# A change to a kernel

A Trainium2 kernel in Tile. Each change is traced through the code before it is run; then its result is given, and at the end why.

## The inputs

From the reference program:

~~~python
D_MODEL = 1024
BATCH = 1
SEQ = 256
DEPTH = 1
HG_HEADS = 4
HG_KDIM = 128
HG_VDIM = 128
HG_KWIDTH = HG_HEADS * HG_KDIM
HG_WIDTH = HG_HEADS * HG_VDIM
DA_HEADS = 4
DA_HEAD_DIM = 64
DA_WIDTH = DA_HEADS * 2 * DA_HEAD_DIM
MIX_WIDTH = HG_WIDTH + DA_WIDTH
IN_SIZES = (HG_KWIDTH, HG_KWIDTH, HG_WIDTH, HG_WIDTH, DA_WIDTH, DA_WIDTH, DA_WIDTH)
IN_WIDTH = sum(IN_SIZES)
D_FF = -(-8 * D_MODEL // (3 * 256)) * 256
CHUNK = 64
Q_BLOCK = 128
EPS = 1e-6
N_MOD = 6
GLA_HEADS = 4
GLA_DK = 128
GLA_DV = 256
GLA_QK = GLA_HEADS * GLA_DK
GLA_V = GLA_HEADS * GLA_DV
GLA_GATE_RANK = 16
GLA_GATE_TEMP = 16.0
RET_HEADS = 4
RET_DK = 256
RET_DV = 512
RET_QK = RET_HEADS * RET_DK
RET_V = RET_HEADS * RET_DV
ROPE_BASE = 10000.0
IN_SPLITS = (GLA_QK, GLA_QK, GLA_V, GLA_V, GLA_GATE_RANK, RET_QK, RET_QK, RET_V, RET_V, D_MODEL, D_MODEL)
D_IN = sum(IN_SPLITS)
N_GROUPS = 4
EXPERTS_PER_GROUP = 8
N_EXPERTS = N_GROUPS * EXPERTS_PER_GROUP
TOP_K_IN_GROUP = 2
EXPERT_HIDDEN = 512
def setup_inputs(seed=0):
    out = dict(first_inputs(seed))
    for name, value in second_inputs(seed + 1).items():
        if name != "x":
            out[name + "_2"] = value
    return out
def setup_inputs(seed=0):
    import zlib
    import numpy as np
    out = dict(_drawn_inputs(seed))
    spreads = {}
    factors = {'hgrn_gnorm_w': 3.169,
     'diff_lambda_k1': 5.668,
     'diff_lambda_q2': 5.68,
     'diff_subln_w': 7.13,
     'norm2_w': 5.772,
     'gla_norm_w_2': 11.398,
     'ret_norm_w_2': 11.847,
     'router_group_b_2': 9.086,
     'norm_ffn_w_2': 3.438,
     'router_expert_b_2': 8.0}
    for name, (base, spread) in spreads.items():
        noise = np.random.default_rng([zlib.crc32(name.encode()), seed]).standard_normal(out[name].shape)
        drawn = base * np.exp(spread * noise) if base else spread * noise
        out[name] = __import__('jax').numpy.asarray(drawn.astype(out[name].dtype))
    for name, factor in factors.items():
        out[name] = (out[name] * factor).astype(out[name].dtype)
    return out
~~~

## The kernel

This version passes the check below. Parts that the changes do not touch are left out, as marked.

~~~python
from contextlib import ExitStack
import concourse.bass as bass
import concourse.tile as tile
from concourse import mybir
from concourse._compat import with_exitstack
F32 = mybir.dt.float32
F32R = mybir.dt.float32r
I32 = mybir.dt.int32
AF = mybir.ActivationFunctionType
ALU = mybir.AluOpType
AX = mybir.AxisListType
PSUM = bass.MemoryType.PSUM
EPS = 1e-6
D = 1024
# ... lines 15 to 17 left out
NE = 32
NR = 4
NST = 7
# ... lines 21 to 23 left out
PIECES = ((0, 512), (512, 256), (768, 256))
# ... lines 25 to 40 left out
def _constants():
# ... lines 42 to 46 left out
    for n, m in enumerate(LEVELS):
# ... lines 48 to 53 left out
    for b, heads in enumerate(((0, 1, 2, 3), (0, 1, 2, 3))):
# ... lines 55 to 70 left out
def rows(a):
    return a.rearrange("t (p c) -> t p c", c=8)
def perm(a):
    return a.rearrange("t (c p) -> t p c", c=8)
# ... lines 75 to 83 left out
class Net:
    def __init__(self, ctx, tc, t, out, cap=64):
# ... lines 86 to 89 left out
        self.ps = ent(tc.tile_pool(name="ps", bufs=8, space=PSUM))
        self.st = ent(tc.tile_pool(name="st", bufs=NST))
    def psum(self):
        return self.ps.tile([128, 512], F32, name="acc")[:, :]
    def w4(self, dt=F32, n=1024):
        return self.p4.tile([128, n], dt, name="w4", tag="w4")[:, :]
# ... lines 96 to 103 left out
    def load(self, view, c, n):
        t = self.st.tile([128, 2048], F32, name="stage", tag="stage")
# ... lines 106 to 126 left out
    def push(self, st, shape, parts, cb=None, rot=False, now=False, low=None):
        nc = self.nc
        n = shape[0] * shape[1]
        src, pat, kw = st, "p (a b) -> p a b", dict(a=shape[0])
        if rot:
            src, pat, kw = st.rearrange("p c (e two) -> p c two e", two=2), "p (a b c) -> p a b c", dict(a=shape[0], b=2)
# ... lines 133 to 145 left out
    def step(self):
# ... lines 147 to 149 left out
        for i, part in enumerate(u.parts):
            part(u.h, u.l)
# ... lines 152 to 155 left out
        if u.cb and not u.now:
            self.late.append(u.cb)
# ... lines 158 to 162 left out
    def run_late(self):
        late, self.late = self.late, []
        for f in late:
# ... lines 166 to 184 left out
        while (self.main or self.bg) if g is None else (g is self.main or g in self.bg):
            self.pump(1 + len(self.bg))
            self.run_late()
    def part_b(self, h, l, x, c0, nk, f, o, first, last):
        nc = self.nc
        for c in range(nk):
            ws = slice(c * 256 + f * 128, c * 256 + (f + 1) * 128)
            nc.tensor.matmul(o, h[:, ws], x.h[c0 + c], start=first and c == 0, stop=False)
            nc.tensor.matmul(o, h[:, ws], x.l[c0 + c], start=False, stop=False)
            nc.tensor.matmul(o, l[:, ws], x.h[c0 + c], start=False, stop=last and c == nk - 1)
    def part_a(self, p, h, l, x, c0, j0, n, tiles=(0, 1)):
        nc = self.nc
        for j in range(j0, j0 + n):
            c = c0 + j
# ... lines 199 to 204 left out
    def proj_b(self, w, col, ncol, x, cb, rot=False, name=None, start=None):
        for u in range(ncol // 256):
            p = []
            def part(f, p=p, u=u):
                def run(h, l):
                    if start and not u + f:
                        start()
                    if not f:
                        p.append(self.psum())
                    self.part_b(h, l, x, 0, 8, f, p[0][:, f * 256:(f + 1) * 256], True, True)
                return run
            self.push(self.load_b(w, col + 256 * u), (8, 256), [part(0), part(1)],
                      lambda u=u, p=p: (cb(u, p.pop()), u + 1 == ncol // 256 and self.ready.add(name)), rot)
    def proj_a(self, w, col, x, cb, name=None):
        p = []
        def part(c0, j0):
            def run(h, l):
                if not c0 + j0:
                    p.extend([self.psum(), self.psum()])
                self.part_a(p, h, l, x, c0, j0, 2)
            return run
# ... lines 226 to 229 left out
        for c0 in (0, 4):
            self.push(self.load_a(w, c0 * 128, col), (4, 512), [part(c0, 0), part(c0, 2)], done if c0 else None, now=True)
    def rows_a(self, w, nk, x, cb, start=None, before=None, ahead=None, mid=None):
        nc = self.nc
        p = []
        def block(c, j, h, l, ts, qs):
# ... lines 236 to 238 left out
            for t in ts:
                xh, xl = x.h[c][:, t * 128:(t + 1) * 128], x.l[c][:, t * 128:(t + 1) * 128]
                s = [slice(j * 1024 + q * 512, j * 1024 + (q + 1) * 512) for q in range(2)]
# ... lines 242 to 246 left out
        for g in range(0, nk, 2):
            parts = [lambda h, l, c=g + j, j=j: block(c, j, h, l, (0, 1), (0, 1)) for j in range(2)]
            st = self.load(w[g * 128:(g + 2) * 128, :].rearrange("(c p) n -> p c n", p=128), 2, 1024)
            self.push(st, (2, 1024), parts if g + 4 < nk else [])
# ... lines 251 to 259 left out
        held, self.queue = self.queue, []
        ahead and ahead()
        for t in range(2):
            for q in range(2):
                for i, u in enumerate(held):
# ... lines 265 to 275 left out
    def square_half(self, h, junk, ss, q):
        s = slice(q * 512, (q + 1) * 512)
        self.nc.scalar.activation(junk[:, s], h[:, s], AF.Square, accum_out=ss[:, q:q + 1])
    def mean_square(self, junk, src, ss, k):
        self.nc.scalar.activation(junk, src, AF.Square, scale=D ** -0.5, accum_out=ss[:, k:k + 1])
# ... lines 281 to 289 left out
    def mean_eps(self, ss):
# ... lines 291 to 293 left out
        nc.vector.tensor_scalar(v, v, 1.0 / D, EPS, op0=ALU.mult, op1=ALU.add)
# ... lines 295 to 299 left out
    def row_rstd(self, h, junk):
        ss = self.sm(2)
        for q in range(2):
            self.square_half(h, junk, ss, q)
        return self.inv_sqrt(self.mean_eps(ss))
# ... lines 305 to 307 left out
    def norm_tr(self, ps, xn, t):
        for c in range(8):
            i = c % 2
            self.nc.tensor.transpose(ps[c // 2][:, i * 256 + t * 128:i * 256 + (t + 1) * 128],
                                     xn[:, c * 128:(c + 1) * 128], self.ident)
    def norm_cols(self, ps, x, scale, shift=None, c0=0, c1=8):
        nc = self.nc
        for c in range(c0, c1, 2):
# ... lines 316 to 330 left out
    def bcast_row(self, ap, n, dt=F32):
        return bass.AP(tensor=ap.tensor, offset=ap.offset, ap=[[0, 128], [1, n]])
    def load_rows(self, eng, rows):
        rt, r0, c0 = self.w2()[:, :128], 0, sum(r for r, _ in self.col.values())
        for name, o, r in rows:
# ... lines 336 to 341 left out
            self.col[name + str(o) if o else name] = (r, c0 + r0)
            r0 += r
        return rt, c0, r0
    def columns(self, rows):
        nc = self.nc
        rt, c0, r = rows
        p = self.psum()
        nc.tensor.transpose(p[:, :r], rt[:r, :], self.ident[:r, :r])
        nc.vector.tensor_copy(self.cols[:, c0:c0 + r], p[:, :r])
    def c(self, name, i=0, n=1):
        c0 = self.col[name][1] + i
        return self.cols[:, c0:c0 + n]
    def start(self):
# ... lines 355 to 363 left out
        self.ident = cst[:, C_ID:C_ID + 128]
# ... lines 365 to 393 left out
        ps = [self.psum() for _ in range(4)]
# ... lines 395 to 399 left out
        self.acc = [self.open_banks()]
        for i, p in enumerate(ps):
            (nc.vector.tensor_copy if i % 2 else nc.scalar.copy)(tr[i], p)
# ... lines 403 to 406 left out
        ps = [self.psum(), self.psum()]
# ... lines 408 to 410 left out
    def load_ada01(self, n):
        return [self.load_b(self.t["w_ada"][0], part * 1024 + n * 256) for part in (1, 0)]
    def mm_ada01(self, sts):
        p = self.psum()
        for k, st in enumerate(sts):
            for c in range(8):
                j = c % 4
                self.nc.tensor.matmul(p[32 * j:32 * (j + 1), k * 256:(k + 1) * 256], self.spad[:, c, :], st[:, c, :],
# ... lines 419 to 424 left out
    def fin_ada01(self, m, n):
        nc, q = self.nc, self.psum()
        self.fin_ada(q, 0, m)
        s = slice(2 * n, 2 * n + 2)
# ... lines 429 to 431 left out
    def mm_ada(self, sts):
        nc = self.nc
        p = self.psum()
        for k, st in enumerate(sts):
            for j in range(4):
                nc.tensor.matmul(p[32 * j:32 * (j + 1), :], self.spad[:, 4 * k + j, :], st[:, j, :],
# ... lines 438 to 443 left out
    def fin_ada(self, q, o, *ms):
        for n, m in enumerate(ms):
            for i in range(4):
                self.nc.tensor.matmul(q[:, o + n * 4 + i:o + n * 4 + i + 1], m[:, i * 128:(i + 1) * 128], self.ones[:, 0:1], start=True, stop=True)
    def gate_tile(self, part):
        g = self.w4b(int(part == 5))
        a = self.t["b_ada"]
        self.nc.sync.dma_start(g, bass.AP(tensor=a.tensor, offset=a.offset + part * 1024, ap=[[0, 128], [1, 1024]]))
        self.modn[part] = g
    def ada(self, part):
        nc, t = self.nc, self.t
        if part in (2, 5):
            self.gate_tile(part)
        def mm(n):
            return self.mm_ada([self.load_a(t["w_ada"][0], k * 512, part * 1024 + n * 512) for k in range(2)])
        def fin(m):
            q = self.psum()
            if part in (2, 5):
# ... lines 462 to 465 left out
        def add(n, q):
            if part in (2, 5):
                g = self.modn[part][:, n * 512:(n + 1) * 512]
                nc.vector.tensor_add(g, g, q)
            else:
                nc.vector.tensor_add(self.modc[:, part - 1, n * 4:(n + 1) * 4], q[:, :4],
                                     self.c("b_ada3072", (part - 3) * 8 + n * 4, 4))
# ... lines 473 to 483 left out
        q = fin(m)
        yield
        add(1, q)
    def decay_scores(self, q, k, b, es, out):
        nc = self.nc
        f = lambda a, n: a.rearrange("p (b i) -> p b i", i=n)
        at = [self.w2() for _ in range(2)]
        out += at
        for a in at:
            nc.gpsimd.memset(a, 0.0)
# ... lines 494 to 500 stand in the diff
        def expo(d, m):
            for x, sign in zip(halves(d, m), (-es, es)):
                nc.scalar.activation(x, x, AF.Exp, scale=sign)
        def factors(d, m):
            lo, hi = halves(d, m)
            nc.vector.tensor_mul(lo, lo, f(k, 2 * m)[:, :, :m])
            nc.vector.tensor_mul(hi, hi, f(q, 2 * m)[:, :, m:])
        ds = {}
        def ahead(n):
            lv = lambda i: LEVELS[i] if 0 <= i < len(LEVELS) else 0
            if lv(n + 1):
                factors(ds[n + 1], lv(n + 1))
            if lv(n + 2):
                expo(ds[n + 2], lv(n + 2))
            if lv(n + 3):
# ... lines 516 to 522 stand in the diff
        yield
        nc.scalar.activation(gk, gk, AF.Exp, scale=-es)
        nc.vector.tensor_mul(gq, gq, q)
        ahead(-3)
        yield
        nc.vector.tensor_mul(gk, gk, k)
        sx = self.w2()
        g3 = lambda a, h, c: a[:, h * 256 + c * 64:h * 256 + (c + 1) * 64]
        for h in range(4):
            nc.vector.tensor_scalar(sx[:, h * 64:(h + 1) * 64], g3(gk, h, 0), eb[:, h * 4 + 1:h * 4 + 2], None, op0=ALU.mult)
            nc.vector.tensor_scalar(sx[:, 256 + h * 64:256 + (h + 1) * 64], g3(gq, h, 3), eb[:, h * 4 + 2:h * 4 + 3], None, op0=ALU.mult)
# ... lines 534 to 538 left out
        for i in range(2):
            for h in range(4):
                nc.tensor.matmul(p2[0:64, i * 256 + h * 64:i * 256 + (h + 1) * 64], g3(gk, h, 2 * i), g3(gq, h, 2 * i + 1), start=True, stop=True)
        for h in range(4):
            for c, qs in enumerate((g3(gq, h, 2), sx[:, 256 + h * 64:256 + (h + 1) * 64])):
                for half, ks in enumerate((sx[:, h * 64:(h + 1) * 64], g3(gk, h, 1))):
                    nc.tensor.matmul(px[half * 64:(half + 1) * 64, h * 128 + c * 64:h * 128 + (c + 1) * 64], ks, qs,
                                     start=True, stop=True, tile_position=(0, 64 * half))
        del gk, gq, sx
# ... lines 548 to 557 left out
        for n, m in enumerate(LEVELS):
# ... lines 559 to 579 left out
            def done(m=m, mask=mask, ps=ps):
                for i in range(2):
                    if m:
                        o4 = at[i].rearrange("p (h b i) -> p h b i", h=4, i=2 * m)[:, :, :, m:]
                        p4 = ps[0][:, i * 256:(i + 1) * 256].rearrange("p (h b i) -> p h b i", h=4, i=m)
                        m4 = mask.rearrange("p (b i) -> p b i", i=m)[:, None, :, :].to_broadcast([128, 4, 64 // m, m])
                    else:
                        o4, p4, m4 = f(at[i], 128), f(ps[i], 128), mask[:, None, :].to_broadcast([128, 4, 128])
# ... lines 588 to 596 left out
    def apply_scores(self, at, atx, i, h, o, v):
        nc = self.nc
        s = slice(h * 128, (h + 1) * 128)
# ... lines 600 to 602 left out
    def squares(self, ps, nh):
# ... lines 604 to 606 left out
        for b, p in enumerate(ps):
# ... lines 608 to 611 left out
    def gate(self, ps, nh, r, gate):
# ... lines 613 to 616 left out
        for b, p in enumerate(ps):
            y = self.w2()
            if gate is None:
                nc.vector.tensor_mul(y.rearrange("p (h v) -> p h v", h=per), p.rearrange("p (h v) -> p h v", h=per),
                                     r[:, b * per:(b + 1) * per, None].to_broadcast([128, per, dv]))
            else:
                for h in range(per):
                    s = slice(h * dv, (h + 1) * dv)
                    nc.vector.scalar_tensor_tensor(y[:, s], p[:, s], r[:, b * per + h:b * per + h + 1], gate(b)[:, s],
# ... lines 626 to 628 left out
    def tr(self, y):
        p = self.psum()
        for j in range(y.shape[1] // 128):
            self.nc.tensor.transpose(p[:, j * 128:(j + 1) * 128], y[:, j * 128:(j + 1) * 128], self.ident)
        return p
    def to_xt(self, p, w, dst, c0, i):
# ... lines 635 to 637 left out
        hi, lo = [v(a)[:, :, i * 128:(i + 1) * 128] for a in (dst.h4[c0 // 4], dst.l4[c0 // 4])]
        if n <= 2:
            for j in range(n):
                e = slice(j, 4, n)
# ... lines 642 to 644 left out
        else:
            u = v(self.w2())
            nc.vector.tensor_mul(u, v(p), w[:, :, None].to_broadcast([128, 4, 128]))
            self.split_x(hi, lo, u)
    def first(self):
# ... lines 650 to 659 left out
        loads = [lambda i=i, m=m: nc.sync.dma_start(lv[:, i, :], t[m])
                 for i, m in enumerate(("diff_lambda_q1", "diff_lambda_q2", "diff_lambda_k1", "diff_lambda_k2"))]
        rows = self.load_rows(loads, [
            ("hgrn_lb_logits", 0, 8), ("b_ada", 3072, 16), ("norm2_w", 0, 8), ("hgrn_gnorm_w", 0, 1),
            ("diff_subln_w", 0, 1), ("norm_mix_w_2", 0, 8), ("gla_gk_bias_2", 0, 4), ("gla_norm_w_2", 0, 2),
            ("ret_norm_w_2", 0, 16), ("norm_ffn_w_2", 0, 8), ("norm_final_w_2", 0, 8)])
# ... lines 666 to 669 left out
        def vectors(rows):
            self.columns(rows)
# ... lines 672 to 700 left out
        def hgrn():
# ... lines 702 to 725 left out
            ys = [self.gate([os[i]], 4, r[i], lambda b_, i=i: g[:, i * 512:(i + 1) * 512])[0] for i in range(2)]
# ... lines 727 to 736 left out
        def attention():
            yield from self.need("aq", "ak")
            def weights(n, i, heads):
# ... lines 740 to 744 left out
                for m in range(2):
                    for j, hd in enumerate(heads):
                        r = slice(m * 64, (m + 1) * 64)
# ... lines 748 to 773 left out
            for n, (i, heads) in enumerate(groups):
# ... lines 775 to 814 left out
            for i in range(2):
                nc.vector.tensor_mul(r[i], r[i], r0[i])
                ys.append(self.gate([os[i]], 4, r[i], None)[0])
# ... lines 818 to 823 left out
        def adas():
            for part in (2, 3, 4):
                yield from self.ada(part)
                yield
        def on_f(i, p):
            s = slice(i * 512, (i + 1) * 512)
            nc.scalar.activation(f[:, s], p, AF.Sigmoid)
            for j in range(2):
                hd = 2 * i + j
                s = slice(hd * 256, (hd + 1) * 256)
# ... lines 834 to 836 left out
        acc, tr = self.acc, self.tr_x
        cols = lambda n: self.norm_cols(tr, u, lambda k_: self.a1[:, k_:k_ + 1], lambda k_: self.modc[:, 0, k_:k_ + 1], 2 * n, 2 * n + 2)
        def quarter(qr, n, st, between=None):
            col, cb, name = cbs[n]
            def part(f0):
                def run(wh, wl):
                    if f0 and between:
                        between()
                    if len(acc) <= n:
                        acc.append(self.open_banks())
                    for pairs in (((wh, u.h), (wh, u.l)), ((wl, u.h),)):
                        for f_ in (f0, f0 + 1):
                            o = acc[n][f_ // 2][:, (f_ % 2) * 256:(f_ % 2 + 1) * 256]
                            for c in range(2):
                                ws, kc = slice(c * 512 + f_ * 128, c * 512 + (f_ + 1) * 128), qr * 2 + c
                                for wt, x in pairs:
                                    nc.tensor.matmul(o, wt[:, ws], x[kc], start=False, stop=wt is wl and kc == 7 and f_ % 2 == 1)
                return run
            def done():
                for i in range(2):
                    cb(i, acc[n].pop(0))
                self.ready.add(name)
            self.push(st, (2, 512), [part(0), part(2)], done if qr == 3 else None)
        def quarter_load(qr, n):
            st = self.load(w[qr * 256:(qr + 1) * 256, cbs[n][0]:cbs[n][0] + 512].rearrange("(c p) n -> p c n", p=128), 2, 512)
            two()
            return st
        self.rates = (0,)
        vec = vectors(rows)
# ... lines 866 to 873 left out
        for qr in range(4):
            for n in range(3):
                st = quarter_load(qr, n)
# ... lines 877 to 886 left out
                quarter(qr, n, st, (lambda qr=qr: rest[qr + 1]()) if n == 2 and qr < 3 else None)
# ... lines 888 to 915 left out
        def gate_0():
            ps = []
            def part(f, low):
                def run(wh, wl):
                    if not low:
                        ps.append(self.psum()[:, :256])
                    for c in range(8):
                        ws = slice(c * 256 + f * 128, c * 256 + (f + 1) * 128)
                        for w_, x in ((wh, u2.l),) if low else ((wh, u2.h), (wl, u2.h)):
                            nc.tensor.matmul(ps[f], w_[:, ws], x[c], start=not low and not c and w_ is wh, stop=low and c == 7)
                return run
# ... lines 927 to 931 left out
            self.push(self.load_b(t["w_ffn_gate"][0], 0), (8, 256), [part(f, low) for low in (False, True) for f in range(2)], done, low=nc.gpsimd)
# ... lines 933 to 942 left out
        gate = lambda g0: self.proj_b(t["w_ffn_gate"][0], g0, 256, u2, on_g(g0))
        up = lambda g0: self.proj_b(t["w_ffn_up"][0], g0, 256, u2, on_u(g0))
        def add_gated(i, q_, p, part):
            s = slice(q_ * 512, (q_ + 1) * 512)
            y = self.w2()
            nc.vector.tensor_mul(y, p, self.modn[part][:, s])
# ... lines 949 to 954 left out
        def turn(i):
# ... lines 956 to 964 left out
            part = lambda a, b: a[b // 4].rearrange("p (c t) -> p c t", c=4)[:, :, i * 128:(i + 1) * 128]
# ... lines 966 to 974 left out
            nc.scalar.activation(part(u2.h4, 4), us[1], AF.Copy)
            for b in (0, 4):
                (nc.vector if i else nc.gpsimd).tensor_sub(part(u2.l4, b), us[b // 4], part(u2.h4, b).bitcast(F32))
        def after_mix(i, q_, p):
# ... lines 979 to 981 left out
            for k in range(n):
                o = slice(k * 512 // n, (k + 1) * 512 // n)
                s = slice(q_ * 512 + o.start, q_ * 512 + o.stop)
# ... lines 985 to 1009 left out
        for g0 in range(0, DFF, 256):
            if g0:
                gate(g0)
            up(g0)
        fw = self.w4b(0)
        nc.sync.dma_start(fw, self.bcast_row(t["final_norm_w"], D))
# ... lines 1016 to 1040 left out
        def mean_squares(i, q_):
            s = slice(q_ * 512, (q_ + 1) * 512)
# ... lines 1043 to 1049 left out
        def start():
            fwn.append(self.w4())
            nc.sync.dma_start(fwn[0], self.bcast_row(t["norm_mix_w_2"], D))
            nc.gpsimd.tensor_mul(fwn[0], fwn[0], fw)
        def after_ff(i, q_, p):
# ... lines 1055 to 1061 left out
            for k in range(n):
                o = slice(k * w, (k + 1) * w)
                s = slice(q_ * 512 + o.start, q_ * 512 + o.stop)
# ... lines 1065 to 1078 left out
            s = slice(q_ * 512, (q_ + 1) * 512)
            y = self.x1[i]
            nc.gpsimd.tensor_mul(y[:, s], h[i][:, s], fw[:, s])
# ... lines 1082 to 1088 left out
        for i in range(2):
# ... lines 1090 to 1092 left out
            nc.vector.scalar_tensor_tensor(v2[:, 1:2], v2[:, 1:2], 1.0 / D, v2[:, 0:1], op0=ALU.mult, op1=ALU.add)
# ... lines 1094 to 1096 left out
    def rope(self):
# ... lines 1098 to 1100 left out
        nc.sync.dma_start(pi_, self.bcast_row(t["positions_2"], 256))
# ... lines 1102 to 1115 left out
        for i, off in enumerate((0.25, 0.0)):
# ... lines 1117 to 1130 left out
    def lead_load(self):
        nc, w = self.nc, self.t["w_in_2"][0]
        t = self.st.tile([128, 2048], F32, name="stage", tag="stage").rearrange("p (c n) -> p c n", c=8)
        for f, col in enumerate((3072, 0)):
# ... lines 1135 to 1142 left out
    def second(self):
# ... lines 1144 to 1156 left out
        def gla():
# ... lines 1158 to 1181 left out
            for i in range(2):
# ... lines 1183 to 1191 left out
                ys = self.gate(os, 4, r, lambda b_, i=i: gg[i][:, b_ * 512:(b_ + 1) * 512])
# ... lines 1193 to 1215 left out
        def on_lead():
            dg = self.w2()[:, :256]
            for i in range(2):
                nc.vector.tensor_scalar(dg[:, i * 128:(i + 1) * 128], self.ident, r1[i], None, op0=ALU.mult)
# ... lines 1220 to 1239 left out
        def part_k(wh, wl):
            pk.append(self.psum())
            for c in range(8):
                ws = slice(c * 128, (c + 1) * 128)
                for n, (wt, x) in enumerate(((wh, u.h), (wh, u.l), (wl, u.h))):
# ... lines 1245 to 1258 left out
        nc.vector.tensor_mul(self.trig, self.trig, rb[:, None, :].to_broadcast([128, 2, 256]))
        cosb = self.trig[:, 0:1, :].to_broadcast([128, 2, 256])
        sinb = self.trig[:, 1:2, :].to_broadcast([128, 2, 256])
        for n, base in enumerate((3088, 4112)):
# ... lines 1263 to 1275 left out
        def branch_gate(m):
            def cb(i, p):
                o = m[i // 2][:, (i % 2) * 512:(i % 2 + 1) * 512]
                nc.vector.tensor_mul(o.rearrange("p (e t) -> p e t", e=2), p.rearrange("p (e t) -> p e t", e=2),
                                     rb[:, None, :].to_broadcast([128, 2, 256]))
# ... lines 1281 to 1352 left out
        for g in range(4):
            ps = []
            def part(j, f, ps=ps, g=g):
                def run(wh, wl):
                    if not g + j + f:
                        self.drain()
                    if not j + f:
                        ps.extend([self.psum(), self.psum()])
                    self.part_b(wh, wl, rt, 8 * j, 8, f, ps[f][:, :256], j == 0, j == 1)
                return run
            def done(g=g, ps=ps):
                for f in range(2):
                    c = 2 * g + f
                    s = slice((c % 4) * 256, (c % 4 + 1) * 256)
# ... lines 1367 to 1370 left out
            for j in range(2):
                self.push(self.load_b(wr[1024 * j:1024 * (j + 1), :], 256 * g), (8, 256), [part(j, 0), part(j, 1)], done if j else None)
# ... lines 1373 to 1377 left out
        nc.sync.dma_start(br[:, 0:4], self.bcast_row(t["router_group_b_2"], 4))
        nc.sync.dma_start(br[:, 4:36], self.bcast_row(t["router_expert_b_2"], 32))
        def before():
            self.wr = self.w4()[:, :512].rearrange("p (c n) -> p c n", c=8)
            nc.gpsimd.memset(self.wr[:, :, 36:], 0.0)
            nc.vector.tensor_mul(self.wr[:, :, :36], wr[:, :, :36], self.c("norm_ffn_w_2", 0, 8)[:, :, None].to_broadcast([128, 8, 36]))
            self.swap()
            self.load_ahead(NFW)
            self.fw = self.w4()
            nc.sync.dma_start(self.fw, self.bcast_row(t["norm_ffn_w_2"], D))
# ... lines 1388 to 1390 left out
        self.r3, self.uh, self.ul, self.lp = [], [None, None], [None, None], [None, None]
# ... lines 1392 to 1398 left out
        def add_h(i, q_, p):
            n = 2 if i and q_ else 1
            for k in range(n):
                o = slice(k * 512 // n, (k + 1) * 512 // n)
                s = slice(q_ * 512 + o.start, q_ * 512 + o.stop)
# ... lines 1404 to 1407 left out
            if q_:
# ... lines 1409 to 1412 left out
                self.r3.append(self.inv_sqrt(self.mean_of(ss[i], 2 + i)))
# ... lines 1414 to 1416 left out
    def tr_0(self, i):
        if i:
            self.hf = self.w4()
            self.nc.gpsimd.tensor_mul(self.hf[:, :512], self.h[1][:, :512], self.fw[:, :512])
# ... lines 1421 to 1423 left out
        self.nc.scalar.copy(self.ht[i][:, :512], p)
        yield
        self.logits(i, 0, 4)
    def tr_1(self, i):
# ... lines 1428 to 1430 left out
        self.nc.scalar.copy(self.ht[i][:, 768:], p[1][:, :256])
        yield
        self.logits(i, 4, 8)
    def logits(self, i, c0, c1):
        nc = self.nc
        if not c0:
            self.lp[i] = self.psum()
        p = self.lp[i]
        for c in range(c0, c1):
# ... lines 1440 to 1442 left out
    def choose(self, i):
        nc, V, tl = self.nc, self.nc.vector, self.tl
        rev4, rev32 = self.cst[:, C_REV:C_REV + 4], self.cst[:, C_REV + 4:C_REV + 36]
        g4 = lambda a: a.rearrange("p (g e) -> p g e", g=4)
        lg = tl(36)
        V.scalar_tensor_tensor(lg, self.lp[i][:, :36], self.r3[i], self.br, op0=ALU.mult, op1=ALU.add)
        yield
        gl, el = lg[:, :4], lg[:, 4:]
        m, nm, f, e4, pen = tl(1), tl(1), tl(1), tl(4), tl(4)
# ... lines 1452 to 1457 left out
        gs = self.gs[i] = tl(1)
        nc.scalar.activation(tl(4), gl, AF.Exp, bias=nm, accum_out=gs)
# ... lines 1460 to 1462 left out
        em, e1, o1, em2, e2 = tl(32), tl(32), tl(32), tl(32), tl(32)
        V.scalar_tensor_tensor(g4(em), pen[:, :, None].to_broadcast([128, 4, 8]), 1e30, g4(el), op0=ALU.mult, op1=ALU.add)
        yield
        v1, f1, v2, f2 = tl(1), tl(1), tl(1), tl(1)
# ... lines 1467 to 1484 left out
    def place_of(self, i):
        nc, V = self.nc, self.nc.vector
        away = self.tl(32)
# ... lines 1488 to 1493 left out
        self.spread(self.sp[:, i, :], i, 0)
        ex, v1, v2 = self.tl(1), *self.o[i][3:]
        nc.scalar.activation(ex, v1, AF.Exp, scale=-1.0, bias=v2)
        self.ex[i] = ex
    def gates_of(self, i):
        V, tl = self.nc.vector, self.tl
        o1, e2, f2 = self.o[i][:3]
        w1, w2, o2 = tl(1), tl(1), tl(32)
# ... lines 1502 to 1507 left out
        late = self.late[:, i, :]
        V.tensor_scalar(late, self.rank[i], float(self.cap), None, op0=ALU.is_ge)
        V.tensor_mul(late, late, self.G[i])
# ... lines 1511 to 1513 left out
        if i:
            nc.tensor.matmul(p[:, :32], self.ones, self.M[0], start=True, stop=False)
        nc.tensor.matmul(p[:, :32], tri, self.M[i], start=not i, stop=True)
        self.rank[i] = p[:, :32]
        return p
    def route_0(self, i):
        nc, V = self.nc, self.nc.vector
        scr, used = self.w4(), [0]
        def tl(n):
            used[0] += n
# ... lines 1524 to 1530 stand in the diff
        yield next(t)
        next(t)
        V.scalar_tensor_tensor(perm(x), rows(self.h[0]), self.r3[0], rows(self.fw), op0=ALU.mult, op1=ALU.mult)
        yield
        next(t, 0)
# ... lines 1536 to 1541 stand in the diff
        for n, _ in enumerate(g):
            if n % 5 == 4:
                yield
        while not self.last:
            yield
        self.ranks(0)
        yield
        self.rt = self.w4(F32R)
        self.sp = self.rt[:, :512].rearrange("p (i s) -> p i s", i=2)
        for _ in self.place_of(0):
            pass
    def route_1(self, i):
        nc, V, x, hf = self.nc, self.nc.vector, self.x[1], self.hf
        nc.gpsimd.tensor_mul(hf[:, 512:], self.h[1][:, 512:], self.fw[:, 512:])
# ... lines 1556 to 1558 left out
        next(t, 0)
        self.xg = [self.w4().rearrange("p (c s) -> p c s", c=4) for _ in range(2)]
        while len(self.side) > 1:
            yield
        d0 = self.dispatch(0)
        g = self.choose(1)
        next(g), next(g)
        uh, ul = self.uh[1], self.ul[1] = self.w4(F32R), self.w4(F32R)
        next(d0)
        for q in range(2):
            k, s = slice(q * 4, (q + 1) * 4), slice(q * 512, (q + 1) * 512)
# ... lines 1570 to 1575 stand in the diff
        for _ in d0:
            pass
        for _ in self.place_of(1):
            pass
        p = self.psum()
        for i in range(2):
            nc.tensor.matmul(p[:, :32], self.ones, self.M[i], start=not i, stop=i == 1)
        for _ in self.dispatch(1):
            pass
        for i in range(2):
# ... lines 1586 to 1590 left out
    def dispatch(self, i):
        nc = self.nc
        ps = []
        for c in range(0, 8, 2):
            p = self.psum()
            for j in range(2):
                s = slice((c + j) * 128, (c + j + 1) * 128)
                nc.tensor.matmul(p[:, j * 256:(j + 1) * 256], self.uh[i][:, s], self.sp[:, i, :], start=True, stop=False)
                nc.tensor.matmul(p[:, j * 256:(j + 1) * 256], self.ul[i][:, s], self.sp[:, i, :], start=False, stop=True)
            ps.append(p)
        yield
        for c in range(0, 8, 2):
# ... lines 1603 to 1606 left out
            else:
                nc.scalar.copy(o, p)
    def spread(self, o, i, e0):
        self.nc.vector.tensor_tensor(o.rearrange("p (e s) -> p e s", e=NR),
                                     self.cst[:, C_IOTA:C_IOTA + 64][:, None, :].to_broadcast([128, NR, 64]),
                                     self.place[i][:, e0:e0 + NR, None].to_broadcast([128, NR, 64]), op=ALU.is_equal)
    def tiles_e(self):
        def columns(kind, e, c0, n, split=False):
            w = self.weights(kind, e)
            yield self.load_tile(w[0][:, :, c0:c0 + n], 4, n)
            m = 2 if split else 4
            for c in range(0, 4, m):
                yield self.load_tile(w[1][:, c:c + m, c0:c0 + n], m, n)
# ... lines 1620 to 1625 left out
        for e in range(0, NE - 4, 2):
            for kind in ("gate", "up", "down"):
                yield from whole(kind, e)
        yield from whole("gate", NE - 4)
        yield from whole("up", NE - 4)
        yield from whole("gate", NE - 2)
        yield from columns("down", NE - 4, 0, 512)
        yield from whole("up", NE - 2)
        yield from columns("down", NE - 4, 512, 512)
        for c0, n in PIECES:
            yield from columns("down", NE - 2, c0, n, c0 + n == D)
# ... lines 1637 to 1645 left out
    def slot(self):
# ... lines 1647 to 1649 left out
        return (self.st, "stage") if kind == "S" else (self.early, f"early{n}") if kind == "E" else (self.st2, f"late{n}")
# ... lines 1651 to 1663 left out
    def slots_of(self, e0):
        nc, dsp = self.nc, self.sp
        if e0:
            for i in range(2):
                self.spread(dsp[:, i, :], i, e0)
        for i in range(2):
            nc.vector.tensor_mul(self.dg[:, i, :].rearrange("p (e s) -> p e s", e=NR),
                                 dsp[:, i, :].rearrange("p (e s) -> p e s", e=NR).bitcast(F32),
                                 self.G[i][:, e0:e0 + NR, None].to_broadcast([128, NR, 64]))
    def turn_slots(self):
        nc, p = self.nc, self.psum()
        for pr in range(2):
            for i in range(2):
                nc.tensor.transpose(p[:, pr * 256 + i * 128:pr * 256 + (i + 1) * 128], self.dg[:, i, pr * 128:(pr + 1) * 128], self.ident)
# ... lines 1678 to 1681 left out
    def fetch(self):
        nc, dsp = self.nc, self.sp
        for c in range(0, 8, 2):
            p = self.psum()
            for j in range(2):
                s = slice((c + j) * 128, (c + j + 1) * 128)
                for n, (src, i) in enumerate(((self.uh, 0), (self.ul, 0), (self.uh, 1), (self.ul, 1))):
                    nc.tensor.matmul(p[:, j * 256:(j + 1) * 256], src[i][:, s], dsp[:, i, :], start=n == 0, stop=n == 3)
            (nc.scalar.copy if c % 4 else nc.vector.tensor_copy)(self.xg[c // 4][:, c % 4:c % 4 + 2, :], p.rearrange("p (c s) -> p c s", c=2))
# ... lines 1691 to 1694 left out
    def combine(self, os, pr, y, s=slice(None), start=False, stop=False):
# ... lines 1696 to 1699 left out
    def pairs(self, y):
# ... lines 1701 to 1705 left out
        before, first = None, True
# ... lines 1707 to 1712 left out
        for rd in range(NE // NR - 1):
            for pr in range(2):
                self.hidden(self.xg, pr, hid)
                add(0)
                if pr:
                    add(1)
                self.hidden_rows(hid)
                if not pr:
                    add(1)
                    g = self.turn_slots()
# ... lines 1723 to 1728 stand in the diff
                    self.down(p, hid, [lambda c, w=w: w(c)[:, q * 512:(q + 1) * 512] for w in ws])
                    self.weigh(ys[q], p, g[:, pr:pr + 1])
                before = pr
                if rd == JOIN_ROUND and pr == 0:
                    for i in range(2):
# ... lines 1734 to 1739 stand in the diff
        ps = []
        for n in range(2):
            o = self.psum()
            ws = self.pair_e(8)
            for c in range(8):
                for j in range(2):
                    s0 = (2 * pr + j) * 64
                    nc.tensor.matmul(o[64 * j:64 * (j + 1), :], xg[c // 4][:, c % 4, s0:s0 + 64], ws[j](c),
                                     start=c == 0, stop=c == 7, tile_position=(0, 64 * j))
            ps.append(o)
# ... lines 1750 to 1755 left out
    def hidden_rows(self, hid):
        p = self.psum()
        h4 = hid.rearrange("s (p c) -> s c p", c=4)
        for c in range(4):
            self.nc.tensor.transpose(p[:, c * 128:(c + 1) * 128], h4[:, c, :], self.ident)
        self.nc.scalar.copy(hid, p)
# ... lines 1762 to 1766 left out
    def norm_weights(self):
        nc = self.nc
        self.fin_w, diag = self.w4(), self.w4()
        for c in range(8):
            nc.vector.tensor_scalar(diag[:, c * 128:(c + 1) * 128], self.ident, self.c("norm_final_w_2", c), None, op0=ALU.mult)
        def spread(q):
            p = self.psum()
            nc.tensor.matmul(p, self.ones, diag[:, q * 512:(q + 1) * 512], start=True, stop=True)
            nc.scalar.copy(self.fin_w[:, q * 512:(q + 1) * 512], p)
        return spread
    def part(self, y):
        nc = self.nc
        (_, _), (_, w1), (c2, w2) = PIECES
        last = self.w4()
        for i in range(2):
            nc.vector.tensor_copy(last[:, i * w2:(i + 1) * w2], y[i][1][:, w1:])
        def join():
            self.acc = [[y[i][0], y[i][1][:, :w1], self.psum()[:, :w2]] for i in range(2)]
            for i in range(2):
                nc.tensor.matmul(self.acc[i][2], self.ident, last[:, i * w2:(i + 1) * w2], start=True, stop=False, skip_group_check=True)
        return join
    def finish(self, y, last):
        nc, h = self.nc, self.h
        c2 = PIECES[2][0]
        hid = [self.gh[:, 512:], self.gh[:, :512]]
        self.hidden(self.xg, 0, hid[0])
# ... lines 1793 to 1799 stand in the diff
            self.weigh(t, p, gate[:, pr:pr + 1])
            return t
        p1, w1, y1 = {}, {}, {}
        def products(n, chunks=(0, 1, 2, 3)):
            c0, w = PIECES[n]
            if not chunks[0]:
                p1[n] = self.psum()[:, :w]
                t = [[self.tile_e()] for _ in range(2)]
                if n == 2:
                    t[1].append(self.tile_e())
                w1[n] = [lambda c, a=a: a[c * len(a) // 4][:, c % (4 // len(a)), :] for a in t]
# ... lines 1811 to 1813 left out
        def combine(pr, n, t, s=slice(None)):
            self.combine([self.acc[0][n], self.acc[1][n]], pr, t, s, stop=pr == 1)
        def squares(n):
            c0, w = PIECES[n]
            s = slice(c0, c0 + w)
            for i in range(2):
                nc.scalar.activation(hid[0][:, :w], self.acc[i][n], AF.Square, scale=D ** -0.5, accum_out=ss[i][:, n:n + 1])
                if n < 2:
                    nc.vector.tensor_mul(o[i][:, s], self.acc[i][n], self.fin_w[:, s])
        def half(q):
            p = self.psum()
            self.down(p, hid[0], [lambda c, w=w: w[:, c, :] for w in [self.tile_e() for _ in range(2)]])
            t = weigh(0, p, 512)
            def add():
                for n in ((1, 2) if q else (0,)):
                    c0, w = PIECES[n]
                    combine(0, n, t, slice(c0 - q * 512, c0 - q * 512 + w))
            return add
# ... lines 1832 to 1839 stand in the diff
        self.hidden_rows(hid[1])
        add = half(1)
        o = [self.w4(), self.w4()]
        products(0)
        add()
        products(1)
        combine(1, 0, y1[0])
        squares(0)
        products(2, (0, 1))
        products(2, (2, 3))
# ... lines 1850 to 1852 left out
            nc.vector.tensor_scalar(ss[i][:, 3:], ss[i][:, 0:1], ss[i][:, 1:2], EPS, op0=ALU.add, op1=ALU.add)
        combine(1, 2, y1[2])
        squares(2)
        r = []
        for i in range(2):
            v = self.sm(1)
            nc.vector.tensor_add(v, ss[i][:, 2:3], ss[i][:, 3:])
            r.append(self.inv_sqrt(v))
        for i in range(2):
            nc.scalar.activation(o[i][:, :512], o[i][:, :512], AF.Copy, scale=r[i])
# ... lines 1863 to 1883 stand in the diff
                for name, k in (("expert_w_gate_2", 8), ("expert_w_up_2", 8), ("expert_w_down_2", 4)):
                    w[name] = []
                    for half in range(2):
                        x = self.st.tile([128, 2048], F32, name="ovw", tag="stage")
                        nc.sync.dma_start(x.rearrange("p (c n) -> p c n", c=k // 2),
                                          t[name][0, bass.ds(e, 1)].rearrange("o (p c) n -> p (o c) n", c=k)[:, half * k // 2:(half + 1) * k // 2, :])
                        w[name].append(x)
                wd = w["expert_w_down_2"]
                gate = self.sm(2)
                nc.vector.tensor_copy(gate, self.late[:, :, bass.ds(e, 1)].rearrange("p i o -> p (i o)"))
                hid = self.w4().rearrange("p (f s) -> p f s", f=4)
                for f in range(4):
                    both = self.psum()
                    pg, pu = both[:, :256], both[:, 256:]
                    for p, name in ((pg, "expert_w_gate_2"), (pu, "expert_w_up_2")):
                        for c in range(8):
                            w4 = w[name][c // 4].rearrange("p (c m f) -> p c f m", c=4, f=4)
                            nc.tensor.matmul(p, w4[:, c % 4, f, :], ut[c // 4][:, c % 4, :], start=c == 0, stop=c == 7)
                    nc.scalar.activation(hid[:, f, :], pg, AF.Silu)
                    nc.vector.tensor_mul(hid[:, f, :], hid[:, f, :], pu)
                for i in range(2):
                    for q in range(2):
                        p = self.psum()
                        for f in range(4):
                            nc.tensor.matmul(p, hid[:, f, i * 128:(i + 1) * 128], wd[f // 2][:, (f % 2) * 1024 + q * 512:(f % 2) * 1024 + (q + 1) * 512],
                                             start=f == 0, stop=f == 3)
                        s = slice(q * 512, (q + 1) * 512)
                        nc.vector.scalar_tensor_tensor(h[i][:, s], p, gate[:, i:i + 1], h[i][:, s], op0=ALU.mult, op1=ALU.add)
        with tc.If(n > self.cap):
            for i in range(2):
                o = self.w4()
                r = self.row_rstd(h[i], o)
                nc.vector.scalar_tensor_tensor(o, h[i], r, self.fin_w, op0=ALU.mult, op1=ALU.mult)
                nc.sync.dma_start(self.out[0, i * 128:(i + 1) * 128, :], o)
    def run(self):
        tc = self.tc
        self.h = [self.const.tile([128, 1024], F32, name=f"h{i}") for i in range(2)]
        self.queue, self.late, self.main, self.bg, self.rates, self.n = [], [], None, [], (1,), 0
        self.ready, self.nu = set(), 0
        self.ne, self.te, self.loaded = 0, self.tiles_e(), []
        engines = mybir.EngineType
        with tc.tile_pool(name="p4", bufs=11, reuse_waits="tile") as self.p4, ExitStack() as left, ExitStack() as right:
            pool = lambda stack, name, bufs, **kw: stack.enter_context(tc.tile_pool(name=name, bufs=bufs, reuse_waits="tile", **kw))
            self.p2, self.p4b, self.px, self.ph = pool(left, "p2", 8), pool(left, "p4b", 1), pool(left, "px", 1), pool(right, "ph", 1, side="right")
            def swap():
                left.close()
# ... lines 1930 to 1942 left out
_INS = ["x", "c", "w_ada", "b_ada", "norm1_w", "w_in", "hgrn_lb_logits", "hgrn_gnorm_w", "diff_lambda_q1",
# ... lines 1944 to 1946 left out
        "norm_ffn_w_2", "router_group_w_2", "router_group_b_2", "router_expert_w_2", "router_expert_b_2",
# ... lines 1948 to 1951 left out
def kernel(**inputs):
# ... lines 1953 to 1963 left out
    out = nc.dram_tensor("out_0_dram", (1, T, D), _mybir.dt.float32, kind="ExternalOutput").ap()
# ... lines 1965 to 1968 left out
~~~

## The check

Each version is built for the chip and then run in the instruction-level simulator with its race detector on. The run must end, and the outputs must be finite and agree with the reference within bounds. A version can fail by a data race, a semaphore race, a deadlock, NaN or inf, wrong values, a read of memory that it has not written, or a refusal by the build. The simulator fills memory that was never written with NaN and refuses most reads of bytes that still belong to an earlier tile. Tile gives a tile its slot at its first write; tiles of one tag take their slots in the order in which the code first writes them, while other ready work may be reordered; a deadlock over slots is found when the kernel is built.

## Change 1, to the kernel above

~~~diff
--- before.py
+++ after.py
@@ -494,7 +494,7 @@
         def middle(m):
             d = self.w4()
             bm = f(b, 2 * m)
-            nc.gpsimd.tensor_sub(f(d, 2 * m), bm, bm[:, :, m - 1:m].to_broadcast([128, 512 // m, 2 * m]))
+            nc.vector.tensor_sub(f(d, 2 * m), bm, bm[:, :, m - 1:m].to_broadcast([128, 512 // m, 2 * m]))
             return d
         def halves(d, m):
             return f(d, 2 * m)[:, :, :m], f(d, 2 * m)[:, :, m:]
@@ -516,7 +516,7 @@
                 ds[n + 3] = middle(lv(n + 3))
         gk, gq = self.w4(), self.w4()
         b64 = f(b, 64)
-        nc.gpsimd.tensor_sub(f(gk, 64), b64, b64[:, :, 63:64].to_broadcast([128, 16, 64]))
+        nc.vector.tensor_sub(f(gk, 64), b64, b64[:, :, 63:64].to_broadcast([128, 16, 64]))
         nc.scalar.activation(gq, b, AF.Exp, scale=es)
         eb = self.sm(16)
         nc.scalar.activation(eb, b64[:, :, 63], AF.Exp, scale=es)
@@ -1524,7 +1524,7 @@
             return scr[:, used[0] - n:used[0]]
         self.tl = tl
         self.M, self.place, self.G, self.rank = [tl(32), tl(32)], [tl(32), tl(32)], [tl(32), tl(32)], [None, None]
-        self.late = tl(64).rearrange("p (i e) -> p i e", i=2)
+        self.late, self.rx = tl(64).rearrange("p (i e) -> p i e", i=2), tl(2)
         self.gs, self.ex, self.o = [None, None], [None, None], [None, None]
         x = self.x[0]
         t = self.tr_1(0)
@@ -1536,6 +1536,7 @@
         self.uh[0], self.ul[0] = self.w4(F32R), self.w4(F32R)
         nc.scalar.activation(self.uh[0], x, AF.Copy)
         nc.gpsimd.tensor_sub(self.ul[0], x, self.uh[0].bitcast(F32))
+        nc.gpsimd.tensor_copy(self.rx[:, 0:1], self.r3[0])
         yield
         g = self.choose(0)
         next(g)
@@ -1570,6 +1571,7 @@
             for o in (uh, x):
                 nc.scalar.activation(perm(o)[:, :, k], rows(hf)[:, :, k], AF.Copy, scale=self.r3[1])
             nc.gpsimd.tensor_sub(ul[:, s], x[:, s], uh[:, s].bitcast(F32))
+        nc.gpsimd.tensor_copy(self.rx[:, 1:2], self.r3[1])
         for _ in g:
             pass
         self.ranks(1)
@@ -1723,6 +1725,8 @@
                     self.slots_of((rd + 1) * NR)
                 else:
                     self.fetch()
+                    if rd == NE // NR - 2:
+                        spread = self.norm_weights()
                 ws = self.pair_e(4)
                 for q in range(2):
                     p = self.psum()
@@ -1734,6 +1738,8 @@
                         for q in range(2):
                             nc.tensor.matmul(y[i][q], self.ident, self.h[i][:, q * 512:(q + 1) * 512], start=False, stop=False,
                                              skip_group_check=True)
+        spread(0)
+        spread(1)
         return lambda: (add(0), add(1))
     def hidden(self, xg, pr, hid, between=None):
         nc = self.nc
@@ -1793,7 +1799,7 @@
         last()
         self.hidden_rows(hid[0])
         gate = self.turn_slots()
-        join, spread = self.part(y), self.norm_weights()
+        join = self.part(y)
         ss = [self.sm(4) for _ in range(2)]
         def weigh(pr, p, n):
             t = self.w4(F32R).rearrange("p (k n) -> p k n", k=2)[:, :, :n]
@@ -1832,8 +1838,6 @@
         adds = []
         def between():
             adds.append(half(0))
-            for q in range(2):
-                spread(q)
             join()
         self.hidden(self.xg, 1, hid[1], between)
         adds.pop()()
@@ -1863,21 +1867,22 @@
             nc.vector.scalar_tensor_tensor(o[i][:, c2:], self.acc[i][2], r[i], self.fin_w[:, c2:], op0=ALU.mult, op1=ALU.mult)
             nc.vector.tensor_scalar(o[i][:, 512:c2], o[i][:, 512:c2], r[i], None, op0=ALU.mult)
             nc.sync.dma_start(self.out[0, i * 128:(i + 1) * 128, :], o[i])
-        for n, (c0, w) in enumerate(PIECES):
-            for i in range(2):
-                (nc.vector.tensor_copy if i else nc.scalar.copy)(h[i][:, c0:c0 + w], self.acc[i][n])
     def overflow(self):
         nc, t, tc, h = self.nc, self.t, self.tc, self.h
         n = nc.values_load(self.maxcount[0:1, 0:1], min_val=0, max_val=256)
         with tc.If(n > self.cap):
             ut = [self.w4().rearrange("p (c s) -> p c s", c=4) for _ in range(2)]
-            x = self.w4()
+            x, fw = [self.w4(), self.w4()], self.w4()
+            nc.sync.dma_start(fw, self.bcast_row(t["norm_ffn_w_2"], D))
+            for i in range(2):
+                nc.vector.scalar_tensor_tensor(perm(x[i]), rows(h[i]), self.rx[:, i:i + 1], rows(fw), op0=ALU.mult, op1=ALU.mult)
+            for n, (c0, w) in enumerate(PIECES):
+                for i in range(2):
+                    (nc.vector.tensor_copy if i else nc.scalar.copy)(h[i][:, c0:c0 + w], self.acc[i][n])
             for c in range(8):
                 p = self.psum()
                 for i in range(2):
-                    s, o = slice(c * 128, (c + 1) * 128), slice(i * 512 + c % 4 * 128, i * 512 + (c % 4 + 1) * 128)
-                    nc.vector.tensor_add(x[:, o], self.uh[i][:, s].bitcast(F32), self.ul[i][:, s].bitcast(F32))
-                    nc.tensor.transpose(p[:, i * 128:(i + 1) * 128], x[:, o], self.ident)
+                    nc.tensor.transpose(p[:, i * 128:(i + 1) * 128], x[i][:, c * 128:(c + 1) * 128], self.ident)
                 nc.vector.tensor_copy(ut[c // 4][:, c % 4, :], p[:, :256])
             with tc.For_i(0, NE, 1) as e:
                 w = {}
~~~

### Trace

1. The hunks, in order.
 - `decay_scores`: two `nc.gpsimd.tensor_sub` become `nc.vector.tensor_sub`, writing w4 tiles `d` and `gk`.
 - `route_0`: `self.rx = tl(2)`, two more columns of `scr` (one w4 tile, 1024 fp32 columns).
 - `route_0` and `route_1`: `nc.gpsimd.tensor_copy(self.rx[:, i:i+1], self.r3[i])`.
 - `pairs`: `spread = self.norm_weights()` after the `fetch` of round `NE // NR - 2`, and `spread(0)`, `spread(1)` after the loop. w4 tiles `fin_w` and `diag`, two PSUM tiles.
 - `finish`: `norm_weights` and the spread calls leave, as do the final copies of `self.acc` into `h`.
 - `overflow`: `x` becomes two w4 tiles rebuilt from `h`, `rx` and a fresh `fw`. The `acc` to `h` copies move inside the If. The transposes read `x[i]`.

2. Vector subtraction. The operands are `b` and a broadcast view of `b`, output a w4 tile. GpSimd read them in the old line, and the Trainium skill ("PSUM — Partial Sum Buffer") says GpSimd cannot access PSUM, so `b` is in SBUF. Both inputs come from the same tile and start at the same partition, so the hazard of two SBUF inputs in different quadrants does not arise. Shapes are `[128, 512//m, 2m]` on both sides: m=32 gives 16 by 64, total 1024.

3. Could a wait for a w4 slot on the Vector queue now deadlock? `ahead(n)` issues `factors(ds[n+1])`, `expo(ds[n+2])`, then `middle`. The factors of the older level are written before the middle of the newer one, so what feeds the matmuls that free an older `d` stands ahead. Slots are taken at first write in code order, and neither the order of w4 first writes nor the readers of each tile changes with the engine. The slot graph has the same edges except for the engine. The PSUM evacuations in `done` of the level before are written ahead of the subtraction in `ahead(n)`. No cycle follows from the printed lines.

4. `rx` space in `scr`. Printed `tl` calls: M, place, G 3*64=192, late 64, rx 2: 258. One `choose`: 36+3+4+4+1+4+160+4=216, two give 432. `place_of` 32+1, `gates_of` 1+1+32: 67 for each i, 134. Printed total 824 of 1024. Calls in left-out lines are not countable, so a full sum cannot be formed; growth is two columns.

5. `rx` writers. Column 0 is copied from `self.r3[0]` after the `scalar_tensor_tensor` in `route_0` that already uses `self.r3[0]`; it is a per-partition column in SBUF filled by `inv_sqrt`. Column 1 is copied after the loop whose activations use `scale=self.r3[1]`. Both are `[128,1]` to `[128,1]`. Both executed before `overflow`. Does `scr` survive until then? `self.late` is part of the same tile and is read in the For loop of `overflow`, after the last read of `rx`. The life of the tile does not change. The copy also takes away any need for the small `r3` tiles to live that long.

6. `norm_weights` in `pairs`. `range(NE // NR - 1)` is rd 0..6, and `NE // NR - 2` is 6. The branch with `slots_of((rd + 1) * NR)` is for pr 0 and the `else` with `fetch` for pr 1, by the shape of the diff and the `if not pr` above. On rd=0 and rd=3 the new condition is false; at rd=6, pr=1 it is true once, so `spread` is bound before `spread(0)`. The local name does not shadow `self.spread`, which is a method reached by attribute.

7. w4 slots (11) at that place. Long-lived: scr, rt, xg 2, uh and ul 4, that is 8, plus hid and ys. Do `diag` and `fin_w` overfill? The old `overflow` read `self.uh` and `self.ul`, so those four tiles lived to the end. In the new version their last reader is the round-6 `fetch`, which fills xg for the last four experts. `diag` is first written after that `fetch` in code order, so four slots come free for two new tiles. `fetch` needs only `dsp`, uh, ul, PSUM and the old xg read by `hidden`, none of which waits for `diag`. `fin_w` is first written in `spread(0)`, after ys. The wait is met.

8. `finish` afterwards: scr, rt, self.gh, ys until `last()`, xg 2, fin_w, `last`, t tiles, o 2, with uh/ul gone and `diag` gone after `spread(1)`. Pressure falls by up to four tiles. `squares(n)` and the last scaling read `self.fin_w`, written in `spread(0)` and `spread(1)`, which cover columns 0..511 and 512..1023. No printed line of `finish` still names `spread`.

9. PSUM in `pairs`: four `y` banks stay open and `spread` takes one fresh bank of eight at a time, evacuated by `nc.scalar.copy`. Its `start=True` clears has_written bits only in its own bank, per the same PSUM page, so the open sums in `y` are safe. The pending `add(0), add(1)` in the lambda read SBUF ys tiles and need no new bank in the printed lines.

10. The PSUM life of `acc`. Six tiles (i 0,1 by n 0,1,2), one bank each, now stay allocated until the copies in the If. Between `squares(2)` and the If the printed lines request no bank: `inv_sqrt` lies in left-out lines, but its inputs are small SBUF columns. Even then two banks remain. Inside the If the first `self.psum()` comes after the six copies in code order, and the copies need no bank. The transposes rotate through two free banks, then more.

11. The copies use Scalar for i=0 and Vector for i=1. `acc[0][n]` and `acc[1][n]` are different tiles, so different banks. `acc[i][1]` is `y[i][1][:, :w1]` and `acc[i][2]` is a separate bank. No bank is touched by both engines.

12. Does `h` still hold the pre-expert rows at `overflow`? `h` is a const tile. In the rounds it is read by the identity matmul at `JOIN_ROUND`. The only printed write in `finish` was the removed copy. `rows(h[i])` is read before the copy overwrites `h[i]`, and Tile orders that write after the read. `acc` already contains `h` through the JOIN, so the loop's `h + gate*p` starts from the same value as before.

13. Values of x. Old i=0: `perm(x) = rows(h[0]) * r3[0] * rows(fw)`, split into uh plus ul. Old i=1: `hf = h*fw`, scaled by `r3[1]`, in the same `perm` layout. New: `perm(x[i]) = rows(h[i]) * rx[:, i] * rows(fw)`, `fw` being the broadcast of `norm_ffn_w_2`, the same source as `self.fw`. The chunk `x[i][:, c*128:(c+1)*128]` equals the old slice `s`. c=0: columns 0..127; c=7: 896..1023. Output goes to `p[:, i*128:...]`, unchanged.

14. Slots inside the If: scr, fin_w, ut 2, x 2, fw make 7, plus perhaps two `o` of `finish` until their DMA ends, 9, then hid 10. x and fw die before the loop. Within 11. `fw` is filled by a sync DMA before its read, and Tile supplies that wait.

15. Reads in the If of tiles allocated outside it were already made (`uh`, `ul`, `late`); PSUM tiles now join them. The branch is one scheduled unit, and its reads depend on the last matmuls of `combine(1, 2, ...)`, already awaited by `squares(2)` before it.

16. Weighing: no fault was found. The riskiest new access is the read of `h[i]` and `acc` inside `overflow`, closed by the removal of the copies in `finish` and by their new place after the `scalar_tensor_tensor`. The remaining doubts are the left-out `tl` calls and slot counts near 11, where the change mainly lowers pressure. The forecast is a pass.

Verdict before the run: it passes the check (chance of passing: 83 in 100).

### Result

The version deadlocked.

~~~text
DeadlockException: Deadlock detected!
Tile acc_9255 (needed by I-9228, BassTileLoopBlock from kernel.py::1887) is waiting for a slot of tag 'acc' (without tag= or offset=, a tile's tag is its name) of pool 'ps' (bufs=8); only 6 of that tag's slots are held (by acc_7184, acc_7185, acc_7186, acc_7187, acc_9010, acc_9011), but this control-flow block can't start until as many are free as its body uses.
If the tiles on a line above must be live at the same time, raise bufs= for their tag or give some of them another tag.
  line 1970, in kernel: with _tile.TileContext(nc) as tc:
~~~

## Trying a fix

The loop block at line 1887, `with tc.For_i(0, NE, 1) as e:`, needs `acc` slots from `ps` (bufs=8), and six are held. By count these are the four `y` banks plus the two from `join`: 3 entries for each of 2 row tiles in `self.acc`. The change moved their last readers, the copies into `h`, inside the If; likely the outer tiles are released only after that block, so the copies do not free them for a nested loop. Two slots remain, while one iteration requests 4 `both` and 4 `p`, eight tiles. A repair must make the loop fit two banks. Opening two banks before it, and alternating them for transposes and products, keeps the copies conditional; copying ahead of the If would restore the removed unconditional work.

~~~diff
--- before.py
+++ after.py
@@ -1874,4 +1874,5 @@
             ut = [self.w4().rearrange("p (c s) -> p c s", c=4) for _ in range(2)]
             x, fw = [self.w4(), self.w4()], self.w4()
+            banks = [self.psum(), self.psum()]
             nc.sync.dma_start(fw, self.bcast_row(t["norm_ffn_w_2"], D))
             for i in range(2):
@@ -1881,5 +1882,5 @@
                     (nc.vector.tensor_copy if i else nc.scalar.copy)(h[i][:, c0:c0 + w], self.acc[i][n])
             for c in range(8):
-                p = self.psum()
+                p = banks[c % 2]
                 for i in range(2):
                     nc.tensor.transpose(p[:, i * 128:(i + 1) * 128], x[i][:, c * 128:(c + 1) * 128], self.ident)
@@ -1899,5 +1900,5 @@
                 hid = self.w4().rearrange("p (f s) -> p f s", f=4)
                 for f in range(4):
-                    both = self.psum()
+                    both = banks[f % 2]
                     pg, pu = both[:, :256], both[:, 256:]
                     for p, name in ((pg, "expert_w_gate_2"), (pu, "expert_w_up_2")):
@@ -1909,5 +1910,5 @@
                 for i in range(2):
                     for q in range(2):
-                        p = self.psum()
+                        p = banks[q]
                         for f in range(4):
                             nc.tensor.matmul(p, hid[:, f, i * 128:(i + 1) * 128], wd[f // 2][:, (f % 2) * 1024 + q * 512:(f % 2) * 1024 + (q + 1) * 512],
~~~

The loop now requests no `acc` slot; the If requests two, so six held plus two make eight. Both banks are first written by the transposes, before the loop. Each reuse starts a fresh sum, and Tile orders it after the previous readers. The new risk is that no bank is spare, and a w4 shortage could still appear: scr, fin_w, two `ut`, two `x`, `fw`, two `o` and `hid` make at most ten of eleven, left-out holders aside. A pass is likely. Chance of passing: 82 in 100.

The patched version passed the check.

The pass confirms that the loop no longer lacks slots; it does not show when the outer banks are given back, and the patched version was not run on a chip. The patch cures the fault and keeps the copies conditional. The loop's products now alternate over two banks, so each waits for the last readers of the sum before it in the same bank. The "must" of the try is too strong: the starting kernel, with the copies ahead of the If, passed with the loop's `self.psum()` calls as they were. The w4 sum stays an estimate, since it sets left-out holders aside.

## Why change 1 failed

The deciding rule is in the message: this control-flow block can't start until as many slots are free as its body uses. The block is the loop nested in the If.

In the starting kernel the copies at the end of `finish`, ahead of the If, were the last printed readers of `self.acc`. The banks could therefore be given back before the loop asked for any.

On a chip. The build stops while the instructions are being ordered, so no program exists and nothing reaches a chip.

On a chip. The build stops while the instructions are being ordered, so no program exists and nothing reaches a chip.

The trace in hindsight. Step 10 went wrong. It counted six held banks and two free, then closed with "The transposes rotate through two free banks, then more". That assumed that the slots come back once the copies inside the If are done, and it looked only at the transposes. The loop's own `self.psum()` calls were not set against the two free banks.

Step 15 noted that "PSUM tiles now join them" and that "The branch is one scheduled unit", but asked only about data dependence, not about when slots of outer tiles return or what the nested `tc.For_i` needs at its start.

Step 14 counted w4 slots through the If and the loop, and no step did so for tag `acc` in the loop. Step 16's "the change mainly lowers pressure" speaks of the slots "near 11", those of w4. The step left out PSUM, where six tiles gained a longer life, and its forecast of a pass was wrong.

The printed evidence was `bufs=8`, the moved copies and the loop's `both = self.psum()` and `p = self.psum()`. The patched version passed with those two calls gone and the copies still inside the If.

To carry over. When a change moves the last read of outer tiles into a `tc.If` that holds a loop, count those tiles as held at the loop's start and compare the slots left of their tag with what the loop body requests of that tag.
